# Gate and merge phase of the mixer: projection order, per-group softmax statistics, and the tile tags that hold gates and mixed outputs

A Trainium2 kernel in Tile, reviewed for correctness before it was run.

## The reference

~~~python
import jax, jax.numpy as jnp
from jax import lax
import numpy as np
D_MODEL = 1024
BATCH = 1
SEQ = 512
DEPTH = 2
HEAD_DIM = 64
DIL_PAIRS = ((128, 1), (512, 4), (2048, 16))
N_DIL_GROUPS = len(DIL_PAIRS)
DIL_HEADS_PER_GROUP = 4
DIL_HEADS = N_DIL_GROUPS * DIL_HEADS_PER_GROUP
SB_HEADS = 4
DIL_WIDTH = DIL_HEADS * HEAD_DIM
SB_WIDTH = SB_HEADS * HEAD_DIM
DIL_OUT_WIDTH = DIL_HEADS_PER_GROUP * HEAD_DIM
N_BRANCHES = 2
IN_COLS = 3 * DIL_WIDTH + 3 * SB_WIDTH + N_BRANCHES * D_MODEL
D_FF = 2816
CONV_WIDTH = 3
ROPE_THETA = 500000.0
ROPE_DIM = HEAD_DIM // 4
Q_BLOCK = 128
NORM_EPS = 1e-5
MAX_POS_OFFSET = 4096
MASK_VALUE = -1e30
kernel_name = "hybrid_dilated_stickbreaking_convffn"
def rms_norm(x, gain):
    xf = x.astype(jnp.float32)
    xf = xf * lax.rsqrt(jnp.mean(xf * xf, axis=-1, keepdims=True) + NORM_EPS)
    return (xf * gain.astype(jnp.float32)).astype(x.dtype)
def rope_tables(positions, dtype):
    inv_freq = ROPE_THETA ** (-jnp.arange(0, ROPE_DIM, 2, dtype=jnp.float32) / ROPE_DIM)
    ang = positions.astype(jnp.float32)[..., None] * inv_freq
    return (jnp.cos(ang)[:, :, None, None, :].astype(dtype),
            jnp.sin(ang)[:, :, None, None, :].astype(dtype))
def apply_partial_rope(x, cos, sin):
    half = ROPE_DIM // 2
    x1, x2, rest = x[..., :half], x[..., half:ROPE_DIM], x[..., ROPE_DIM:]
    return jnp.concatenate([x1 * cos - x2 * sin, x2 * cos + x1 * sin, rest], axis=-1)
def dilated_attention(q, k, v):
    b, s = q.shape[0], q.shape[1]
    n_blocks = s // Q_BLOCK
    scale = HEAD_DIM ** -0.5
    qs = [q[:, :, g] for g in range(N_DIL_GROUPS)]
    ks = [k[:, :, g] for g in range(N_DIL_GROUPS)]
    vs = [v[:, :, g] for g in range(N_DIL_GROUPS)]
    def block(t0):
        t = t0 + jnp.arange(Q_BLOCK)
        outs, lses = [], []
        for g, (window, dil) in enumerate(DIL_PAIRS):
            n_keys = window // dil + 1
            idx = t[:, None] - dil * jnp.arange(n_keys)[None, :]
            valid = idx >= 0
            idx = jnp.maximum(idx, 0)
            qg = lax.dynamic_slice_in_dim(qs[g], t0, Q_BLOCK, axis=1)
            kg = ks[g][:, idx]
            vg = vs[g][:, idx]
            sc = jnp.einsum('bqhd,bqkhd->bhqk', qg, kg).astype(jnp.float32) * scale
            sc = jnp.where(valid[None, None], sc, MASK_VALUE)
            m = jnp.max(sc, axis=-1, keepdims=True)
            p = jnp.exp(sc - m)
            den = jnp.sum(p, axis=-1)
            o = jnp.einsum('bhqk,bqkhd->bqhd', p, vg.astype(jnp.float32))
            o = o / jnp.transpose(den, (0, 2, 1))[..., None]
            outs.append(o)
            lses.append(m[..., 0] + jnp.log(den))
        o_all = jnp.stack(outs, axis=0)
        w = jax.nn.softmax(jnp.stack(lses, axis=0), axis=0)
        w = jnp.transpose(w, (0, 1, 3, 2))[..., None]
        return jnp.sum(w * o_all, axis=0).astype(q.dtype)
    out = lax.map(block, jnp.arange(n_blocks) * Q_BLOCK)
    return jnp.moveaxis(out, 0, 1).reshape(b, s, DIL_OUT_WIDTH)
def stick_breaking_attention(q, k, v):
    b, s = q.shape[0], q.shape[1]
    n_blocks = s // Q_BLOCK
    scale = HEAD_DIM ** -0.5
    key_pos = jnp.arange(s)
    def block(t0):
        qb = lax.dynamic_slice_in_dim(q, t0, Q_BLOCK, axis=1)
        z = jnp.einsum('bqhd,bkhd->bhqk', qb, k).astype(jnp.float32) * scale
        t = t0 + jnp.arange(Q_BLOCK)
        causal = key_pos[None, :] < t[:, None]
        log_keep = jnp.where(causal, jax.nn.log_sigmoid(-z), 0.0)
        suffix = lax.cumsum(log_keep, axis=3, reverse=True) - log_keep
        attn = jnp.where(causal, jnp.exp(jax.nn.log_sigmoid(z) + suffix), 0.0)
        return jnp.einsum('bhqk,bkhd->bqhd', attn, v.astype(jnp.float32)).astype(q.dtype)
    out = lax.map(block, jnp.arange(n_blocks) * Q_BLOCK)
    return jnp.moveaxis(out, 0, 1).reshape(b, s, SB_WIDTH)
def conv_ffn(h, w_up, conv_w, conv_b, w_down):
    up = h @ w_up
    a, bval = up[..., :D_FF], up[..., D_FF:]
    a = lax.conv_general_dilated(a, conv_w[:, None, :].astype(a.dtype), window_strides=(1,),
                                 padding=((CONV_WIDTH - 1, 0),),
                                 dimension_numbers=('NWC', 'WIO', 'NWC'),
                                 feature_group_count=D_FF) + conv_b
    return (jax.nn.silu(a) * bval) @ w_down
def setup_inputs(seed: int = 0) -> dict:
    key = jax.random.key(seed)
    ks = jax.random.split(key, 16)
    f32 = jnp.float32
    nrm = lambda k, shape, s: jax.random.normal(k, shape, f32) * s
    x = jax.random.normal(ks[0], (BATCH, SEQ, D_MODEL), f32)
    offset = jax.random.randint(ks[1], (BATCH, 1), 0, MAX_POS_OFFSET, dtype=jnp.int32)
    positions = offset + jnp.arange(SEQ, dtype=jnp.int32)[None, :]
    return {
        "x": x,
        "positions": positions,
        "norm_mix": 1.0 + nrm(ks[2], (DEPTH, D_MODEL), 0.05),
        "w_in": nrm(ks[3], (DEPTH, D_MODEL, IN_COLS), D_MODEL ** -0.5),
        "b_gate": nrm(ks[4], (DEPTH, N_BRANCHES * D_MODEL), 0.1),
        "w_proj_a": nrm(ks[5], (DEPTH, DIL_OUT_WIDTH, D_MODEL), DIL_OUT_WIDTH ** -0.5),
        "w_proj_b": nrm(ks[6], (DEPTH, SB_WIDTH, D_MODEL), SB_WIDTH ** -0.5),
        "w_out": nrm(ks[7], (DEPTH, D_MODEL, D_MODEL), D_MODEL ** -0.5),
        "norm_ffn": 1.0 + nrm(ks[8], (DEPTH, D_MODEL), 0.05),
        "w_up": nrm(ks[9], (DEPTH, D_MODEL, 2 * D_FF), D_MODEL ** -0.5),
        "conv_w": nrm(ks[10], (DEPTH, CONV_WIDTH, D_FF), CONV_WIDTH ** -0.5),
        "conv_b": nrm(ks[11], (DEPTH, D_FF), 0.02),
        "w_down": nrm(ks[12], (DEPTH, D_FF, D_MODEL), D_FF ** -0.5),
        "norm_final": 1.0 + nrm(ks[13], (D_MODEL,), 0.05),
    }
def reference(x, positions, norm_mix, w_in, b_gate, w_proj_a, w_proj_b, w_out,
              norm_ffn, w_up, conv_w, conv_b, w_down, norm_final):
    b, s, _ = x.shape
    cos, sin = rope_tables(positions, x.dtype)
    splits = np.cumsum([DIL_WIDTH, DIL_WIDTH, DIL_WIDTH, SB_WIDTH, SB_WIDTH, SB_WIDTH]).tolist()
    for l in range(DEPTH):
        h = rms_norm(x, norm_mix[l])
        proj = h @ w_in[l]
        dq, dk, dv, sq, sk, sv, gate_logits = jnp.split(proj, splits, axis=-1)
        dshape = (b, s, N_DIL_GROUPS, DIL_HEADS_PER_GROUP, HEAD_DIM)
        dq = apply_partial_rope(dq.reshape(dshape), cos, sin)
        dk = apply_partial_rope(dk.reshape(dshape), cos, sin)
        dv = dv.reshape(dshape)
        sshape = (b, s, SB_HEADS, HEAD_DIM)
        y_a = dilated_attention(dq, dk, dv) @ w_proj_a[l]
        y_b = stick_breaking_attention(sq.reshape(sshape), sk.reshape(sshape), sv.reshape(sshape)) @ w_proj_b[l]
        gates = jax.nn.sigmoid(gate_logits + b_gate[l])
        mixed = gates[..., :D_MODEL] * y_a + gates[..., D_MODEL:] * y_b
        x = x + mixed @ w_out[l]
        h = rms_norm(x, norm_ffn[l])
        x = x + conv_ffn(h, w_up[l], conv_w[l], conv_b[l], w_down[l])
    return rms_norm(x, norm_final)
_drawn_inputs = setup_inputs
def setup_inputs(seed=0):
    import zlib
    import numpy as np
    out = dict(_drawn_inputs(seed))
    spreads = {}
    factors = {'b_gate': 2.758, 'conv_b': 4.159}
    for name, (base, spread) in spreads.items():
        noise = np.random.default_rng([zlib.crc32(name.encode()), seed]).standard_normal(out[name].shape)
        drawn = base * np.exp(spread * noise) if base else spread * noise
        out[name] = __import__('jax').numpy.asarray(drawn.astype(out[name].dtype))
    for name, factor in factors.items():
        out[name] = (out[name] * factor).astype(out[name].dtype)
    return out
~~~

## The kernel before

This version passed the check below.

~~~python
import math
from contextlib import ExitStack, nullcontext
import numpy as np
import concourse.bass as bass
import concourse.tile as tile
from concourse import mybir
from concourse._compat import with_exitstack
F32 = mybir.dt.float32
F32R = mybir.dt.float32r
BF16 = mybir.dt.bfloat16
I32 = mybir.dt.int32
AF = mybir.ActivationFunctionType
ALU = mybir.AluOpType
AX = mybir.AxisListType
PSUM = bass.MemoryType.PSUM
L = 2
T = 512
D = 1024
KD = 8
FF = 2816
MF = 22
EPS = 1e-5
NEG = -1e30
GROUPS = (4, 4, 4, 4, 3, 3)
ND = 4
V_PAIRS = ((11, 6), (7, 8))
NRING = 12
NG = 12
NVT = 8
NB = 32
NRAW = 5
H = (slice(0, 256), slice(256, 512))
LNEXP = "natural_log_exp_and_others"
MIX_ORDER = (("gate", 0), ("gate", 1), ("gate", 2), ("p", 0), ("gate", 3), ("p", 1), ("p", 2), ("p", 3))
CONVS = {0: (0, 1, 2, 3), 1: (4, 5)}
RB_K = 5
SS_M, RB_M = 1, 7
NV = 120
MAGIC = 12582912.0
PI_LO = 3.1415925
C_ID, C_M0, C_M2, C_TRI, C_STR, C_INV, C_SGN = 0, 128, 384, 512, 640, 768, 769
C_N = 770
SHUF = [i + 8 if i % 16 < 8 else i - 8 for i in range(32)]
def ffn_order():
    out, prev, g0 = [], None, 0
    for n in GROUPS:
        for i in range(n):
            out.append(("up", g0, n, g0 + i))
            if prev:
                out += [("dn", *prev, c) for c in range(4 * i // n, 4 * (i + 1) // n)]
        prev, g0 = (g0, n), g0 + n
    return out + [("dn", *prev, c) for c in range(2)]
def weight_plan():
    plan = []
    c256 = lambda c: [(256 * c, 256 * c + 256)]
    v = [("in", range(KD), c256(a) + c256(b)) for a, b in V_PAIRS]
    plan.append(v[0])
    for c in (9, 10):
        plan.append(("in", range(KD), c256(c)))
    plan.append(v[1])
    for c in (0, 3, 1, 4, 2, 5):
        plan.append(("in", range(KD), c256(c)))
    for what, mp in MIX_ORDER:
        if what == "gate":
            plan.append(("in", range(KD), c256(12 + mp)))
            plan.append(("in", range(KD), c256(16 + mp)))
        else:
            plan.append(("p", range(4), c256(mp)))
    for c in range(4):
        plan.append(("out", range(KD), c256(c)))
    for what, g0, n, c in ffn_order():
        if what == "up":
            plan.append(("up", range(KD), [(128 * c, 128 * c + 128), (FF + 128 * c, FF + 128 * c + 128)]))
        elif g0 + n < MF:
            plan.append(("dn", range(g0, g0 + n), c256(c)))
        else:
            plan.append(("dn", range(g0, g0 + n), [(512 * c, 512 * c + 512)]))
    return plan
def plan_cols(p):
    return len(p[1]) * sum(b - a for a, b in p[2])
def shape_constants():
    c = np.zeros((128, C_N), np.float32)
    p = np.arange(128)[:, None]
    f = np.arange(128)[None, :]
    c[:, C_ID:C_ID + 128] = p == f
    c[:, C_M0:C_M0 + 128] = np.where(f >= p, 0.0, NEG)
    c[:, C_M0 + 128:C_M0 + 256] = np.where(f <= p, 0.0, NEG)
    c[:, C_M2:C_M2 + 128] = np.where((f <= p) & (p % 4 == f % 4), 0.0, NEG)
    c[:, C_TRI:C_TRI + 128] = np.where(p >= f, -1.0, 0.0)
    c[:, C_STR:C_STR + 128] = np.where(p < f, 0.0, NEG)
    inv = [float.fromhex(h) for h in ("0x1.0p+0", "0x1.8d275ep-3", "0x1.34119p-5", "0x1.ddee9cp-8",
                                      "0x1.72ba44p-10", "0x1.1f91fp-12", "0x1.be2188p-15", "0x1.5a0f4ep-17")]
    for r in range(128):
        c[r, C_INV] = inv[r % 8]
        c[r, C_SGN] = -1.0 if r % 16 < 8 else 1.0
    return c
@with_exitstack
def trunk(ctx: ExitStack, tc: tile.TileContext, xt_d, pos_d, cst_d, vec_d, w_d, out_d):
    nc = tc.nc
    V, S, G, PE = nc.vector, nc.scalar, nc.gpsimd, nc.tensor
    one = ctx.enter_context(tc.tile_pool(name="one", bufs=1))
    wp = ctx.enter_context(tc.tile_pool(name="wp", bufs=3))
    sp = ctx.enter_context(tc.tile_pool(name="sp", bufs=1))
    tp = ctx.enter_context(tc.tile_pool(name="tp", bufs=2))
    dp = ctx.enter_context(tc.tile_pool(name="dp", bufs=1, space=bass.MemoryType.DRAM))
    pa = ctx.enter_context(tc.tile_pool(name="pa", bufs=4, space=PSUM))
    pt = ctx.enter_context(tc.tile_pool(name="pt", bufs=4, space=PSUM))
    cnt = [0]
    def nm(s):
        cnt[0] += 1
        return f"{s}_{cnt[0]}"
    def slot(name, dt=F32):
        return sp.tile([128, 512], dt, tag="g", name=nm(name), bufs=NG)
    def vslot(name, dt=F32):
        return sp.tile([128, 512], dt, tag="v", name=nm(name), bufs=NVT)
    def vslot_r(name):
        return vslot(name, F32R)
    def bslot(name, dt=F32):
        return sp.tile([128, 512], dt, tag="b", name=nm(name), bufs=NB)
    def bslot_r(name):
        return bslot(name, F32R)
    def scratch(name, dt=F32):
        return temp(name, dt, bufs=4, tag="S")
    def temp(name, dt=F32, bufs=None, shape=(128, 512), tag=None):
        return tp.tile(list(shape), dt, tag=tag or name, name=nm(name), bufs=bufs)
    def acc():
        return pa.tile([128, 512], F32, tag="acc", name=nm("acc"))
    def att(name):
        return pt.tile([128, 512], F32, tag="att", name=nm(name))
    cst = one.tile([128, C_N], F32, name="cst")
    vec = one.tile([128, L * NV + 8], F32, name="vec")
    nc.scalar.dma_start(vec, vec_d)
    pre = S.preload_act_table_set(LNEXP)
    x_dram = dp.tile([128, KD, T], F32, name="x_dram")
    def x_tiles():
        return [sp.tile([128, 2, T], F32, tag="x", name=nm("x"), bufs=4) for _ in range(4)]
    xp = x_tiles()
    x = [xp[k // 2][:, k % 2] for k in range(KD)]
    nc.sync.dma_start(xp[0][:, 0], xt_d[:, 0])
    ident = cst[:, C_ID:C_ID + 128]
    ones = one.tile([128, 128], F32, name="ones")
    V.memset(ones, 1.0)
    eps_t = one.tile([128, 1], F32, name="eps_t")
    V.memset(eps_t, EPS)
    half_pi = one.tile([128, 1], F32, name="half_pi")
    V.memset(half_pi, math.pi / 2)
    Ct = one.tile([128, T], F32, name="Ct")
    St = one.tile([128, T], F32, name="St")
    def rope_tables(after):
        pf = temp("pf", tag="s1")
        V.tensor_copy(pf[0:1], pos[0:1])
        ps = att("pos")
        PE.matmul(ps, ones[0:1], pf[0:1], start=True, stop=True)
        ang = temp("t1", tag="s1")
        V.tensor_scalar(ang, ps, cst[:, C_INV:C_INV + 1], None, op0=ALU.mult)
        kf = temp("t2", tag="ss")
        V.tensor_scalar(kf, ang, 1.0 / (2 * math.pi), MAGIC, op0=ALU.mult, op1=ALU.add)
        V.tensor_scalar(kf, kf, -MAGIC, None, op0=ALU.add)
        c1 = 6.28125
        c2 = float(np.float32(np.round((2 * math.pi - c1) * 2.0 ** 20) / 2.0 ** 20))
        c3 = 2 * math.pi - c1 - c2
        for c in (c1, c2, c3):
            V.scalar_tensor_tensor(ang, kf, -c, ang, op0=ALU.mult, op1=ALU.add)
        V.tensor_scalar(ang, ang, PI_LO, -PI_LO, op0=ALU.min, op1=ALU.max)
        ab = temp("t3", tag="ss")
        with tc.issue_after(after):
            S.activation(ab, ang, AF.Abs)
        S.activation(St, ang, AF.Sin)
        last = S.activation(Ct, ab, AF.Sin, bias=half_pi, scale=-1.0)
        V.tensor_scalar(St, St, cst[:, C_SGN:C_SGN + 1], None, op0=ALU.mult)
        return preload(last)
    def nat(ap):
        return ap.rearrange("p (i r) -> p r i", r=4)
    def per(ap):
        return ap.rearrange("p (r i) -> p r i", r=4)
    def norm_split(k, gcol, st):
        h, lo = bslot_r("xh"), bslot_r("xl")
        g = vec[:, gcol + k:gcol + k + 1]
        S.activation(h, x[k], AF.Copy, scale=g)
        V.scalar_tensor_tensor(lo, x[k], g, h.bitcast(F32), op0=ALU.mult, op1=ALU.subtract)
        st["x", k] = (h, lo)
    def slot_r(name):
        return slot(name, F32R)
    def sq_sum(k, st):
        a = st.setdefault("a", [])
        if k < 2:
            a.append(scratch("sqa"))
            S.activation(a[k], x[k], AF.Square)
        else:
            q = temp("sq", tag="ta")
            S.activation(q, x[k], AF.Square)
            (V if k % 2 else G).tensor_tensor(a[k % 2], a[k % 2], q, ALU.add)
    def preload(after):
        with tc.issue_after(after.ins):
            return S.preload_act_table_set(LNEXP)
    last_nv = [None]
    def r_cols(sums, n, pre):
        ps = att("ss")
        for i, a in enumerate(sums):
            for c in range(n):
                PE.matmul(ps[:, c:c + 1], a[:, 128 * c:128 * c + 128], ones[:, 0:1], start=i + c == 0,
                          stop=i == len(sums) - 1, skip_group_check=True)
        v, y, t = (temp(w, shape=(128, 8))[:, :n] for w in ("nv", "ny", "nt"))
        last_nv[0] = V.tensor_scalar(v, ps[:, :n], 1.0 / D, EPS, op0=ALU.mult, op1=ALU.add)
        with tc.issue_after(pre.ins):
            S.activation(y, v, AF.Ln)
        S.activation(y, y, AF.Exp, scale=-0.5)
        V.scalar_tensor_tensor(t, y, -0.5, v, op0=ALU.mult, op1=ALU.mult)
        V.tensor_tensor(t, t, y, ALU.mult)
        V.scalar_tensor_tensor(y, t, 1.5, y, op0=ALU.add, op1=ALU.mult)
        return y
    last_row = [None]
    last_b = []
    def r_rows(y, n):
        rp = att("rb")
        for b in range(n):
            last_row[0] = PE.transpose(rp[:, 128 * b:128 * b + 128], y[:, b:b + 1].to_broadcast([128, 128]), ident)
        return rp
    def rsq(st, pre):
        y = r_cols(st["a"], 4, pre)
        r = one.tile([128, T], F32, tag="rbc", name=nm("rbc"), bufs=1)
        rbc = S.activation(r, r_rows(y, 4), AF.Copy)
        return r, y, rbc
    wpos = [0]
    plan = weight_plan()
    offs = np.cumsum([0] + [plan_cols(p) for p in plan])
    def wraw(what, between=None):
        l, i = divmod(wpos[0], len(plan))
        wpos[0] += 1
        assert plan[i][0] == what
        n, out = plan_cols(plan[i]), []
        for c in range(0, n, 1024):
            e = min(n, c + 1024)
            raw = wp.tile([128, 1024], F32, tag="raw", name=nm("raw"), bufs=NRAW)
            o = int(offs[i]) + c
            if between and c == 0:
                nc.sync.dma_start(raw[:, :512], w_d[l, :, o:o + 512])
                between(0)
                nc.sync.dma_start(raw[:, 512:], w_d[l, :, o + 512:o + 1024])
            else:
                nc.sync.dma_start(raw[:, :e - c], w_d[l, :, o:o + e - c])
            if between:
                between(c // 1024 + 1)
            out += [raw[:, a:min(a + 512, e - c)] for a in range(0, e - c, 512)]
        return out, len(plan[i][1])
    def wsplit(src, n=512):
        hi = wp.tile([128, 512], F32R, tag="w", name=nm("hi"), bufs=NRING)
        lo = wp.tile([128, 512], F32R, tag="w", name=nm("lo"), bufs=NRING)
        S.activation(hi[:, :n], src, AF.Copy)
        V.tensor_tensor(lo[:, :n], src, hi[:, :n].bitcast(F32), ALU.subtract)
        return hi, lo
    def wchunk(what, raw=None):
        raw, nk = raw or wraw(what)
        parts = [wsplit(a, a.shape[1]) for a in raw]
        def get(m, k):
            i = m * nk + k
            return [t[:, i % 4 * 128:i % 4 * 128 + 128] for t in parts[i // 4]]
        return get
    def proj(ps, w, xs, m, k0=0, cols=slice(0, T), after=None):
        n = len(xs)
        ps = ps[:, cols]
        for k in range(n):
            h, lo = xs[k][0][:, cols], xs[k][1][:, cols]
            a, b = w(m, k0 + k)
            with tc.issue_after(after[0]) if after and k >= after[1] else nullcontext():
                PE.matmul(ps, a, h, start=k == 0, stop=False)
                PE.matmul(ps, a, lo, start=False, stop=False)
                last = PE.matmul(ps, b, h, start=False, stop=k == n - 1)
        return last
    def split(src, mk, name):
        h, lo = mk(name + "h"), mk(name + "l")
        S.activation(h, src, AF.Copy)
        V.tensor_tensor(lo, src, h.bitcast(F32), ALU.subtract)
        return h, lo
    def vproj(raw, xs, rt, evict):
        ps = [acc() for _ in range(4)]
        for k in range(KD):
            hi, lo = wsplit(raw[k])
            ops = [(b, x, w) for x, w in ((0, hi), (1, hi), (0, lo)) for b in range(4)]
            if k == KD - 1:
                ops.sort(key=lambda o: o[0])
            for i, (b, x, w) in enumerate(ops):
                PE.matmul(ps[b], xs[k][x][:, 128 * b:128 * b + 128], w, start=k == 0 and x == 0 and w is hi,
                          stop=k == KD - 1 and w is lo)
        for b in range(4):
            S.activation(evict(b), ps[b], AF.Copy, scale=rt[:, b:b + 1])
    def by_residue(src, b, dst):
        for r in range(4):
            (nc.sync if r % 2 else nc.scalar).dma_start(dst[r][32 * b:32 * b + 32], src[r::4])
    def rope(q, k, perm):
        v = nat if perm else lambda a: a
        p = per if perm else lambda a: a
        parts = [(16 * (4 * a + 2 * i + j), o[i][64 * j:64 * j + 16]) for a, o in enumerate((q, k)) for i in range(2)
                 for j in range(2)]
        o, t = temp("rot", bufs=1), temp("rott", bufs=1)
        for c, src in parts:
            nc.sync.dma_start(o[c:c + 16], src)
        V.stream_shuffle(t, o, SHUF)
        V.tensor_tensor(p(t), p(t), v(St), ALU.mult)
        V.tensor_tensor(p(o), p(o), v(Ct), ALU.mult)
        V.tensor_tensor(o, o, t, ALU.add)
        for c, dst in parts:
            nc.sync.dma_start(dst, o[c:c + 16])
    def b_ops(hk, BT, eng=G):
        def pair(n, k, src, dst, c):
            hi, lo = dst[0][:, c], dst[1][:, c]
            S.activation(hi, src, AF.Copy)
            last_b.append(V.tensor_tensor(lo, src, hi.bitcast(F32), ALU.subtract))
            if n:
                BT[n, k] = hi, lo
        def plain(k):
            t = bslot_r("Bh"), bslot_r("Bl")
            pair(None, k, hs[k], t, slice(0, T))
            for j in range(2):
                BT[f"{1 + k // 4}{j + 1}", k % 4] = [a[:, H[j]] for a in t]
        tu = [temp("T", tag="s1") for _ in range(2)]
        hs = []
        for k in range(KD):
            hs.append(hk(k))
            if k < 4:
                if k % 2 == 0:
                    t = bslot_r("Bh"), bslot_r("Bl")
                pair("11", k, hs[k][:, H[0]], t, H[k % 2])
        q = {(i, j, k): hs[4 * i + k][:, H[j]] for i in range(2) for j in range(2) for k in range(4)}
        yield
        for n, d, a, b in (("1", (0, 0), (0, 1), (0, 0)), ("2", None, (1, 1), (0, 0)), ("3", (0, 1), (1, 1), (0, 1)),
                           ("4", None, (1, 0), None)):
            if n == "4":
                for k in range(4, KD):
                    plain(k)
            for k in range(4):
                if k % 2 == 0:
                    t = bslot_r("Bh"), bslot_r("Bl")
                t2 = tu[k // 2][:, H[k % 2]]
                o = q[(*d, k)] if d else t2
                eng.tensor_tensor(o, q[(*a, k)], q[(*b, k)] if b else t2, ALU.subtract)
                pair(n, k, o, t, H[k % 2])
            if n in ("2", "3"):
                yield
        yield
    def sprod(ps, w, BT, n, start):
        a, b = w
        for k in range(4):
            hi, lo = BT[n, k]
            c = slice(128 * k, 128 * k + 128)
            PE.matmul(ps, a[:, c], hi, start=start and k == 0, stop=False, skip_group_check=True)
            PE.matmul(ps, a[:, c], lo, start=False, stop=False, skip_group_check=True)
            PE.matmul(ps, b[:, c], hi, start=False, stop=k == 3, skip_group_check=True)
    def strassen(raw, BT, out, v=lambda a: a):
        a11, a12, a21, a22 = raw
        X, Y, Z, W = (acc()[:, 0:256] for _ in range(4))
        S1 = temp("ss")
        s1 = temp("s1")
        p1, U2 = s1[:, H[0]], s1[:, H[1]]
        G.tensor_tensor(S1, a21, a22, ALU.add)
        sprod(X, wsplit(a11), BT, "11", True)
        S.activation(p1, X, AF.Copy)
        G.tensor_tensor(a21, a11, a21, ALU.subtract)
        V.tensor_tensor(a11, S1, a11, ALU.subtract)
        sprod(Y, wsplit(a11), BT, "2", True)
        V.tensor_tensor(U2, Y, p1, ALU.add)
        sprod(Z, wsplit(S1), BT, "1", True)
        V.tensor_tensor(p1, Z, U2, ALU.add)
        sprod(W, wsplit(a21), BT, "3", True)
        V.tensor_tensor(out(1, 1), v(W), v(p1), ALU.add)
        sprod(X, wsplit(a12), BT, "21", False)
        S.activation(out(0, 0), v(X), AF.Copy)
        G.tensor_tensor(a11, a12, a11, ALU.subtract)
        sprod(Z, wsplit(a11), BT, "22", False)
        V.tensor_tensor(out(0, 1), v(Z), v(U2), ALU.add)
        sprod(W, wsplit(a22), BT, "4", False)
        V.tensor_tensor(out(1, 0), v(W), v(U2), ALU.add)
    def bc(ap, n):
        return ap[:, None, :].to_broadcast([128, n, ap.shape[1]])
    def dil_unit(q, k, vv, us, kbs, mask, mst, dst, num):
        nu, nb = len(us), len(kbs) // len(us)
        W, n = nb * 128, 2 * nu
        u0 = us[0]
        nps = att("num").rearrange("p (n t) -> p n t", n=4)
        pTs = []
        pss = [att("qk") for _ in range(2)]
        for i in range(n):
            u, k0 = us[i // 2], kbs[i // 2 * nb] * 128
            for j in range(2):
                rows = slice(64 * j, 64 * j + 64)
                PE.matmul(pss[j][:, i * W:(i + 1) * W], q[i % 2][rows, u * 128:(u + 1) * 128], k[i % 2][rows, k0:k0 + W],
                          start=True, stop=True)
        for j in range(2):
            sc = scratch("sc")
            scv = sc[:, :n * W].rearrange("p (n w) -> p n w", n=n)
            V.scalar_tensor_tensor(scv, pss[j][:, :n * W].rearrange("p (n w) -> p n w", n=n), 0.125, bc(mask, n),
                                   op0=ALU.mult, op1=ALU.add)
            mj = mst[:, u0:u0 + nu, j::2]
            V.tensor_reduce(mj, scv.rearrange("p (a i) w -> p a i w", i=2), AX.X, ALU.max)
            ng = temp("ng", shape=(128, 4))
            V.tensor_scalar(ng[:, :n].rearrange("p (a i) -> p a i", i=2), mj, -1.0, None, op0=ALU.mult)
            ptp = att("pt").rearrange("p (n t) -> p n t", n=4)
            for i in range(n):
                S.activation(scv[:, i], scv[:, i], AF.Exp, bias=ng[:, i:i + 1],
                             accum_out=dst[:, us[i // 2], 2 * (i % 2) + j:2 * (i % 2) + j + 1])
                for b in range(nb):
                    PE.transpose(ptp[:, i * nb + b], scv[:, i, b * 128:(b + 1) * 128], ident)
            pT = temp("pT", shape=(128, 514), bufs=3, tag="au")[:, 0:512].rearrange("p (n t) -> p n t", n=4)
            S.activation(pT[:, :n * nb], ptp[:, :n * nb], AF.Copy)
            pTs.append(pT)
        for i in range(n):
            for b in range(nb):
                for j in range(2):
                    h = 2 * (i % 2) + j
                    PE.matmul(nps[64 * j:64 * j + 64, i], vv[kbs[i // 2 * nb + b]][:, h * 64:(h + 1) * 64],
                              pTs[j][:, i * nb + b], start=b == 0, stop=b == nb - 1, skip_group_check=True)
        for pr in range(2):
            S.activation(num[pr][:, u0 * 128:(u0 + nu) * 128].rearrange("p (a t) -> p a t", a=nu), nps[:, pr:n:2],
                         AF.Copy)
    def sb_pair(q, k, vv, pr):
        pv = att("pv")
        R = [None, None]
        Rs = [None, None]
        for i in (3, 2, 1, 0):
            n = T - 128 * i
            zs = []
            for j in range(2):
                r0 = 64 * j
                z = att("z")[:, :n]
                PE.matmul(z, k[pr][r0:r0 + 64, i * 128:(i + 1) * 128], q[pr][r0:r0 + 64, i * 128:], start=True,
                          stop=False, skip_group_check=True)
                zs.append(z)
            for j in range(2):
                PE.matmul(zs[j][:, :128], id_b, str_b, start=False, stop=False, skip_group_check=True)
            As = []
            for j in range(2):
                z = zs[j]
                e = temp("e", tag="ta")[:, :n]
                S.activation(e, z, AF.Abs)
                S.activation(e, e, AF.Exp, scale=-1.0)
                S.activation(e, e, AF.Ln, bias=1.0)
                s = scratch("sp")[:, :n]
                V.scalar_tensor_tensor(s, z, 0.0, e, op0=ALU.max, op1=ALU.add)
                sh, sl = slot_r("sh")[:, :n], slot_r("sl")[:, :n]
                S.activation(sh, s, AF.Copy)
                V.tensor_tensor(sl, s, sh.bitcast(F32), ALU.subtract)
                PE.matmul(z, tri, sh, start=False, stop=False, skip_group_check=True)
                PE.matmul(z, tri, sl, start=False, stop=i == 3, skip_group_check=True)
                if i < 3:
                    rh, rl = R[j]
                    PE.matmul(z[:, 128:], neg1, rh, start=False, stop=False, skip_group_check=True)
                    PE.matmul(z[:, 128:], neg1, rl, start=False, stop=True, skip_group_check=True)
                a = temp("A", tag="tb")[:, :n]
                S.activation(a, z, AF.Exp)
                As.append(a)
                if i == 3:
                    R[j] = (sh, sl)
                elif i:
                    G.tensor_tensor(s[:, 128:], s[:, 128:], Rs[j], ALU.add)
                    rh = temp("rh", F32R, shape=(128, 514), bufs=3, tag="au")[:, :n]
                    rl = slot_r("rl")[:, :n]
                    S.activation(rh, s, AF.Copy)
                    V.tensor_tensor(rl, s, rh.bitcast(F32), ALU.subtract)
                    R[j] = (rh, rl)
                Rs[j] = s
            for j in range(2):
                h = 2 * pr + j
                PE.matmul(pv[64 * j:64 * j + 64, i * 128:], vv[i][:, h * 64:(h + 1) * 64], As[j],
                          start=i == 3, stop=i == 0, skip_group_check=True)
        return split(pv, slot_r, "yb")
    vcol = lambda l: l * NV
    st = {}
    def load_x(i):
        if i == 0:
            nc.sync.dma_start(xp[0][:, 1], xt_d[:, 1])
        elif i < 4:
            nc.sync.dma_start(xp[i], xt_d[:, 2 * i:2 * i + 2])
    first = wraw("in", load_x)
    nc.sync.dma_start(cst, cst_d)
    pos = temp("pos", I32, tag="ss")
    nc.sync.dma_start(pos[0:1], pos_d)
    for k in range(KD):
        norm_split(k, vcol(0), st)
        sq_sum(k, st)
    tri = one.tile([128, 128], F32R, name="tri")
    V.tensor_copy(tri, cst[:, C_TRI:C_TRI + 128])
    neg1 = one.tile([128, 128], F32R, name="neg1")
    V.tensor_scalar(neg1, ones, -1.0, None, op0=ALU.mult)
    id_b = one.tile([128, 128], BF16, name="id_b")
    V.tensor_copy(id_b, ident)
    str_b = one.tile([128, 128], BF16, name="str_b")
    V.tensor_copy(str_b, cst[:, C_STR:C_STR + 128])
    def final_out(j, rp, tiles):
        for i in tiles:
            o = slot("o").rearrange("p (k t) -> p k t", k=2)
            V.tensor_tensor(o, xp[i][:, :, H[j]], rp[:, None, :].to_broadcast([128, 2, 256]), ALU.mult)
            (nc.sync if i % 2 else nc.scalar).dma_start(out_d[:, 2 * i:2 * i + 2, H[j]], o)
    for l in range(L):
        b0 = vcol(l)
        c_ffn, c_bg, c_cw, c_cb = b0 + 8, b0 + 16, b0 + 32, b0 + 98
        xs = [st["x", k] for k in range(KD)]
        r, rt, rbc = rsq(st, pre)
        va, vb = ([vslot("v") for _ in range(4)] for _ in range(2))
        vproj((first or wraw("in"))[0], xs, rt, lambda b: va[b])
        first = None
        def sb_qk(sc, late):
            w = wchunk("in")
            o = []
            for m in range(2):
                ps = acc()
                proj(ps, w, xs, m)
                t = slot("sbq")
                V.scalar_tensor_tensor(t, ps, sc, r, op0=ALU.mult, op1=ALU.mult)
                o.append(t)
            return o
        q = sb_qk(0.125, False)
        kk = sb_qk(1.0, True)
        stg = {}
        def stage(b):
            stg[b] = scratch("stg")
            return stg[b]
        vproj(wraw("in")[0], xs, rt, stage)
        for b in range(4):
            by_residue(stg[b], b, vb)
        vv = [t[:, 0:256] for t in va]
        if l == 0:
            rope_tables(rbc.ins)
        yb = [sb_pair(q, kk, vv, pr) for pr in range(2)]
        def hx(k):
            V.scalar_tensor_tensor(x[k], x[k], vec[:, b0 + k:b0 + k + 1], r, op0=ALU.mult, op1=ALU.mult)
            return x[k]
        BT = {}
        for _ in b_ops(hx, BT):
            pass
        gqk = {}
        gv = [[t[:, 256:512] for t in va]] + [[t[:, 256 * g:256 * g + 256] for t in vb] for g in range(2)]
        def group_qk(g, i):
            perm = g > 0
            if g < 2:
                o = sp.tile([128, 2, T], F32, tag="x", name=nm("qk"), bufs=4)
                o = [o[:, i] for i in range(2)]
            else:
                o = [bslot("qk") for _ in range(2)]
            if perm:
                strassen(wraw("in")[0], BT, lambda i, j: per(o[i])[:, :, 64 * j:64 * j + 64], nat)
            else:
                strassen(wraw("in")[0], BT, lambda i, j: o[i][:, H[j]])
            gqk[g, i] = o
            if i:
                rope(gqk[g, 0], o, perm)
        mst, dst = ([temp(f"{n}{g}", shape=(128, 4, 4)) for g in range(3)] for n in ("mst", "dst"))
        num = [[slot("num") for _ in range(2)] for _ in range(3)]
        tri_m = cst[:, C_M0 + 128:C_M0 + 256]
        def units(g, us):
            a = (gqk[g, 0], gqk[g, 1], gv[g])
            o = (mst[g], dst[g], num[g])
            if g:
                dil_unit(*a, us, us, cst[:, C_M2:C_M2 + 128] if g == 2 else tri_m, *o)
            else:
                for u in us:
                    dil_unit(*a, (u,), (u - 1, u) if u else (0,), cst[:, C_M0:C_M0 + 256] if u else tri_m, *o)
        group_qk(0, 0)
        group_qk(0, 1)
        for g in range(3):
            units(g, (0, 1))
            if g < 2:
                group_qk(g + 1, 0)
            units(g, (2, 3))
            if g < 2:
                group_qk(g + 1, 1)
        ml = temp("ml", shape=(128, 3, 2, 16))
        for g in range(3):
            dflat, mflat = dst[g].rearrange("p a b -> p (a b)"), mst[g].rearrange("p a b -> p (a b)")
            ld = temp("ld", shape=(128, 16))
            S.activation(ld, dflat, AF.Ln)
            V.tensor_copy(ml[:, g, 0], mflat)
            V.tensor_tensor(ml[:, g, 1], mflat, ld, ALU.add)
        m0 = temp("m0", shape=(128, 4, 2, 4))
        for j in range(2):
            V.tensor_copy(m0[:, :, j], ml[:, 0, j].rearrange("p (b h) -> p b h", b=4))
        ps = att("tr0")
        for b in range(4):
            PE.transpose(ps[0:8, b * 128:(b + 1) * 128], m0[:, b].rearrange("p a b -> p (a b)"), ident)
        rows = scratch("rows")
        V.tensor_copy(per(rows[0:8]), nat(ps[0:8]))
        ps = att("tr1")
        for u in range(4):
            PE.transpose(ps[:, u * 8:(u + 1) * 8], rows[0:8, u * 128:(u + 1) * 128], ident[0:8, 0:8])
        for j in range(2):
            V.tensor_copy(ml[:, 0, j].rearrange("p (b h) -> p b h", b=4),
                          ps[:, :32].rearrange("p (b j h) -> p b j h", b=4, j=2)[:, :, j])
        mx = temp("mx", shape=(128, 16))
        V.tensor_tensor(mx, ml[:, 0, 1], ml[:, 1, 1], ALU.max)
        V.tensor_tensor(mx, mx, ml[:, 2, 1], ALU.max)
        ex = temp("ex", shape=(128, 3, 2, 16))
        mxb = mx[:, None, :].to_broadcast([128, 6, 16])
        V.tensor_tensor(ex.rearrange("p g j n -> p (g j) n"), ml.rearrange("p g j n -> p (g j) n"), mxb, ALU.subtract)
        last_exp = S.activation(ex, ex, AF.Exp)
        sm = temp("sm", shape=(128, 16))
        V.tensor_tensor(sm, ex[:, 0, 1], ex[:, 1, 1], ALU.add)
        V.tensor_tensor(sm, sm, ex[:, 2, 1], ALU.add)
        V.reciprocal(sm, sm)
        V.tensor_tensor(ex[:, :, 0], ex[:, :, 0], sm[:, None, :].to_broadcast([128, 3, 16]), ALU.mult)
        uu = {}
        for pr in range(2):
            for g in (1, 2, 0):
                e = scratch("uu")
                u4 = ex[:, g, 0].rearrange("p (u h) -> p u h", h=4)[:, :, 2 * pr:2 * pr + 2]
                u4 = u4[:, :, :, None].to_broadcast([128, 4, 2, 64])
                ev = e.rearrange("p (u h c) -> p u h c", u=4, h=2)
                if g == 2:
                    S.activation(ev, u4, AF.Copy)
                else:
                    V.tensor_copy(ev, u4)
                uu[g, pr] = e
        ya = []
        for pr in range(2):
            a = slot("ya")
            for g in (1, 2, 0):
                ps = att("ub")
                for u in range(4):
                    PE.transpose(ps[:, u * 128:(u + 1) * 128], uu[g, pr][:, u * 128:(u + 1) * 128], ident)
                n = num[g][pr]
                if g == 1:
                    V.tensor_tensor(a, ps, n, ALU.mult)
                else:
                    t = temp("t0", tag="ta")
                    if g == 2:
                        V.tensor_tensor(t, ps, n, ALU.mult)
                        V.tensor_tensor(a, a, t, ALU.add)
                    else:
                        V.tensor_tensor(per(t), per(ps), nat(n), ALU.mult)
                        b_ = temp("t1", tag="tb")
                        V.tensor_tensor(nat(b_), per(a), per(t), ALU.add)
            ya.append(split(b_, slot_r, "ya"))
        gts, mixed = {}, []
        def gates(mp):
            if mp in (1, 2):
                o = [sp.tile([128, 2, T], F32, tag="x", name=nm("gp"), bufs=4) for _ in range(2)]
                gt = [o[i // 2][:, i % 2] for i in range(4)]
            else:
                gt = [slot("gp") if mp == 3 else sp.tile([128, 512], F32, tag="g0", name=nm("gp"), bufs=4) for _ in range(4)]
            for br in range(2):
                strassen(wraw("in")[0], BT, lambda i, j: gt[2 * br + i][:, H[j]])
                for j in range(2):
                    t = gt[2 * br + j]
                    c = c_bg + 8 * br + 2 * mp + j
                    with tc.issue_after(last_exp.ins):
                        last = S.activation(t, t, AF.Sigmoid, bias=vec[:, c:c + 1])
            gts[mp] = gt
            return last
        def merge(mp):
            w, gt = wchunk("p"), gts[mp]
            for j in range(2):
                for br, y in enumerate((ya, yb)):
                    ps = att("yp")
                    proj(ps, w, y, j, k0=2 * br)
                    V.tensor_tensor(gt[2 * br + j], ps, gt[2 * br + j], ALU.mult)
                V.tensor_tensor(gt[j], gt[j], gt[2 + j], ALU.add)
                mixed.append(split(gt[j], vslot_r if mp < 2 else bslot_r, "mx"))
        for what, mp in MIX_ORDER:
            if what == "gate":
                last_act = gates(mp)
            else:
                merge(mp)
            if (what, mp) == ("gate", 2):
                xp = x_tiles()
                for i in range(4):
                    nc.sync.dma_start(xp[i], (x_dram if l else xt_d)[:, 2 * i:2 * i + 2])
                    x[2 * i:2 * i + 2] = [xp[i][:, 0], xp[i][:, 1]]
        st = {}
        pre = preload(last_act)
        for m in range(KD):
            if m % 2 == 0:
                w = wchunk("out")
            ps = acc()
            proj(ps, w, mixed, m % 2)
            V.tensor_tensor(x[m], ps, x[m], ALU.add)
            norm_split(m, c_ffn, st)
            sq_sum(m, st)
        xs = [st["x", k] for k in range(KD)]
        r, rt, rbc = rsq(st, pre)
        BT = {}
        def hk(k):
            h = (vslot if k < NVT else slot)("h")
            V.scalar_tensor_tensor(h, x[k], vec[:, c_ffn + k:c_ffn + k + 1], r, op0=ALU.mult, op1=ALU.mult)
            return h
        stage = b_ops(hk, BT, V)
        ups = {}
        def up(m):
            if m < ND:
                au = sp.tile([128, 512], F32, tag="g0", name=nm("au"), bufs=4)
                gt = scratch("gt")
                w = wchunk("up")
                for j, (o, ps) in enumerate(((au, acc()), (gt, acc()))):
                    proj(ps, w, xs, j, after=(last_row[0].ins, 0 if m else RB_K) if m + j and m < 2 else None)
                    V.tensor_tensor(o, ps, r, ALU.mult)
            else:
                gt = temp("gt", tag="tb")
                au = temp("au", shape=(128, 514), bufs=3)
                strassen(wraw("up")[0], BT, lambda i, j: (gt if i else au)[:, H[j]])
            ups[m] = au, gt
        def conv(m):
            au, gt = ups[m]
            cw = [vec[:, c_cw + 22 * j + m:c_cw + 22 * j + m + 1] for j in range(3)]
            cv = temp("cv", tag="ta")
            S.activation(cv, au[:, 0:512], AF.Identity, scale=cw[2], bias=vec[:, c_cb + m:c_cb + m + 1])
            with tc.issue_after(last_b[-1].ins) if m < ND else nullcontext():
                V.scalar_tensor_tensor(cv[:, 1:512], au[:, 0:511], cw[1], cv[:, 1:512], op0=ALU.mult, op1=ALU.add)
            V.scalar_tensor_tensor(cv[:, 2:512], au[:, 0:510], cw[0], cv[:, 2:512], op0=ALU.mult, op1=ALU.add)
            last = S.activation(cv, cv, AF.Silu)
            V.tensor_tensor(gt, gt, cv, ALU.mult)
            gs[m] = split(gt, vslot_r if m % 4 == 3 else slot_r, "g")
            return last
        st, gs = {}, {}
        for what, g0, n, c in ffn_order():
            if what == "up":
                if c < ND:
                    next(stage)
                up(c)
                if c == ND - 1:
                    for _ in stage:
                        pass
                elif c >= ND:
                    for m in CONVS.get(c - ND, (c,)):
                        last_act = conv(m)
                continue
            ys = [gs[m] for m in range(g0, g0 + n)]
            if g0 + n < MF:
                w = wchunk("dn")
                for j in range(2):
                    m = 2 * c + j
                    ps = att("dn")
                    proj(ps, w, ys, j)
                    V.tensor_tensor(x[m], ps, x[m], ALU.add)
                continue
            if c == 0:
                pre = preload(last_act)
                ws = []
            ws.append(wchunk("dn"))
            if l + 1 < L:
                for m in range(4 * c, 4 * c + 4):
                    ps = att("dn")
                    proj(ps, ws[c], ys, m % 4)
                    V.tensor_tensor(x[m], ps, x[m], ALU.add)
                    if m % 2:
                        nc.scalar.dma_start(x_dram[:, m - 1:m + 1], xp[m // 2])
                    norm_split(m, vcol(l + 1), st)
                    sq_sum(m, st)
            elif c == 1:
                g = L * NV
                for j in range(2):
                    sums = []
                    for m in range(KD):
                        ps, xm = att("dn"), x[m][:, H[j]]
                        last = proj(ps, ws[m // 4], ys, m % 4, cols=H[j])
                        V.tensor_tensor(xm, ps[:, H[j]], xm, ALU.add)
                        q = (scratch("sqa") if m == 0 else temp("sq", tag="ta"))[:, 0:256]
                        S.activation(q, xm, AF.Square)
                        S.activation(xm, xm, AF.Copy, scale=vec[:, g + m:g + m + 1])
                        if m in (0, KD - 1):
                            sums.append(q)
                        else:
                            (G if m in (2, 4) else V).tensor_tensor(sums[0], sums[0], q, ALU.add)
                        if j and m in (SS_M, RB_M):
                            with tc.issue_after(last.ins):
                                if m == SS_M:
                                    y = r_cols(prev, 2, pre)
                                else:
                                    rp = r_rows(y, 2)[:, 0:256]
                                    final_out(0, rp, range(2))
                    prev = sums
                y = r_cols(sums, 2, pre)
                with tc.issue_after(last_nv[0].ins):
                    final_out(0, rp, (2, 3))
                final_out(1, r_rows(y, 2)[:, 0:256], range(4))
def kernel(x, positions, norm_mix, w_in, b_gate, w_proj_a, w_proj_b, w_out, norm_ffn, w_up, conv_w, conv_b, w_down,
           norm_final):
    import concourse.bacc as _bacc
    import concourse.tile as _tile
    from concourse import mybir as _mybir
    from concourse.bass_utils import run_bass_kernel_spmd as _run
    A = np.asarray
    con = np.ascontiguousarray
    cols = lambda a: A(a).reshape(-1, 128).T
    vec = np.concatenate(
        [b for l in range(L) for b in (cols(A(norm_mix)[l]), cols(A(norm_ffn)[l]), cols(A(b_gate)[l]),
                                       cols(A(conv_w)[l]), cols(A(conv_b)[l]))] + [cols(norm_final)], axis=1)
    mats = {"in": A(w_in), "p": np.concatenate([A(w_proj_a), A(w_proj_b)], axis=1), "out": A(w_out), "up": A(w_up),
            "dn": A(w_down)}
    def chunk(name, ks, rng):
        w = mats[name].reshape(L, -1, 128, mats[name].shape[2])[:, ks.start:ks.stop]
        w = np.concatenate([w[..., a:b] for a, b in rng], axis=3)
        if len(rng) == 2 and name == "in":
            return w.transpose(0, 2, 1, 3).reshape(L, 128, -1)
        w = w.reshape(L, len(ks), 128, -1, 128)
        return w.transpose(0, 2, 3, 1, 4).reshape(L, 128, -1)
    arrays = {
        "xt": con(A(x).reshape(T, KD, 128).transpose(2, 1, 0)),
        "pos": con(A(positions).reshape(1, T)),
        "cst": shape_constants(),
        "vec": con(vec),
        "w": con(np.concatenate([chunk(*p) for p in weight_plan()], axis=2)),
    }
    nc = _bacc.Bacc("TRN2", target_bir_lowering=False, num_devices=1, dynamic_dma_scratch_size=512)
    args = [nc.dram_tensor(f"in_{n}_dram", a.shape, _mybir.dt.from_np(a.dtype), kind="ExternalInput").ap()
            for n, a in arrays.items()]
    out = nc.dram_tensor("out_0_dram", (128, KD, T), F32, kind="ExternalOutput").ap()
    with _tile.TileContext(nc, schedule_with_timeline_sim=True) as tc:
        trunk(tc, *args, out)
    r = _run(nc, [{f"in_{n}_dram": a for n, a in arrays.items()}], core_ids=[0])
    return con(r.results[0]["out_0_dram"].transpose(2, 1, 0)).reshape(1, T, D)
~~~

## The change

The change runs all four gate projections back to back, so the tensor engine has independent work while the dilated-softmax weights are computed. The sigmoids move into the merge step, which takes the stick-breaking branch first. Each dilated group's max and log-sum statistics are now computed as soon as that group's units finish, and each broadcast weight tile is built just before its transposes. Gate 3 moves to the `v` tag, all mixed outputs move to the `b` tag, and the residual reload is placed after the merges that free its tiles.

~~~diff
--- before.py
+++ after.py
@@ -30,9 +30,9 @@
 NB = 32
 NRAW = 5
 H = (slice(0, 256), slice(256, 512))
 LNEXP = "natural_log_exp_and_others"
-MIX_ORDER = (("gate", 0), ("gate", 1), ("gate", 2), ("p", 0), ("gate", 3), ("p", 1), ("p", 2), ("p", 3))
+MIX_ORDER = (("gate", 0), ("gate", 1), ("gate", 2), ("gate", 3), ("p", 1), ("p", 2), ("p", 0), ("p", 3))
 CONVS = {0: (0, 1, 2, 3), 1: (4, 5)}
 RB_K = 5
 SS_M, RB_M = 1, 7
 NV = 120
@@ -553,8 +553,31 @@
                 dil_unit(*a, us, us, cst[:, C_M2:C_M2 + 128] if g == 2 else tri_m, *o)
             else:
                 for u in us:
                     dil_unit(*a, (u,), (u - 1, u) if u else (0,), cst[:, C_M0:C_M0 + 256] if u else tri_m, *o)
+        ml = temp("ml", shape=(128, 3, 2, 16))
+        def stats(g):
+            mflat = mst[g].rearrange("p a b -> p (a b)")
+            ld = temp("ld", shape=(128, 16))
+            S.activation(ld, dst[g].rearrange("p a b -> p (a b)"), AF.Ln)
+            if g:
+                V.tensor_copy(ml[:, g, 0], mflat)
+                V.tensor_tensor(ml[:, g, 1], mflat, ld, ALU.add)
+                return
+            m0 = temp("m0", shape=(128, 4, 2, 4))
+            b4 = lambda t: t.rearrange("p (b h) -> p b h", b=4)
+            V.tensor_copy(m0[:, :, 0], b4(mflat))
+            V.tensor_tensor(m0[:, :, 1], b4(mflat), b4(ld), ALU.add)
+            ps = att("tr0")
+            for b in range(4):
+                PE.transpose(ps[0:8, b * 128:(b + 1) * 128], m0[:, b].rearrange("p a b -> p (a b)"), ident)
+            rows = scratch("rows")
+            V.tensor_copy(per(rows[0:8]), nat(ps[0:8]))
+            ps = att("tr1")
+            for u in range(4):
+                PE.transpose(ps[:, u * 8:(u + 1) * 8], rows[0:8, u * 128:(u + 1) * 128], ident[0:8, 0:8])
+            for j in range(2):
+                V.tensor_copy(b4(ml[:, 0, j]), ps[:, :32].rearrange("p (b j h) -> p b j h", b=4, j=2)[:, :, j])
         group_qk(0, 0)
         group_qk(0, 1)
         for g in range(3):
             units(g, (0, 1))
@@ -562,29 +585,9 @@
                 group_qk(g + 1, 0)
             units(g, (2, 3))
             if g < 2:
                 group_qk(g + 1, 1)
-        ml = temp("ml", shape=(128, 3, 2, 16))
-        for g in range(3):
-            dflat, mflat = dst[g].rearrange("p a b -> p (a b)"), mst[g].rearrange("p a b -> p (a b)")
-            ld = temp("ld", shape=(128, 16))
-            S.activation(ld, dflat, AF.Ln)
-            V.tensor_copy(ml[:, g, 0], mflat)
-            V.tensor_tensor(ml[:, g, 1], mflat, ld, ALU.add)
-        m0 = temp("m0", shape=(128, 4, 2, 4))
-        for j in range(2):
-            V.tensor_copy(m0[:, :, j], ml[:, 0, j].rearrange("p (b h) -> p b h", b=4))
-        ps = att("tr0")
-        for b in range(4):
-            PE.transpose(ps[0:8, b * 128:(b + 1) * 128], m0[:, b].rearrange("p a b -> p (a b)"), ident)
-        rows = scratch("rows")
-        V.tensor_copy(per(rows[0:8]), nat(ps[0:8]))
-        ps = att("tr1")
-        for u in range(4):
-            PE.transpose(ps[:, u * 8:(u + 1) * 8], rows[0:8, u * 128:(u + 1) * 128], ident[0:8, 0:8])
-        for j in range(2):
-            V.tensor_copy(ml[:, 0, j].rearrange("p (b h) -> p b h", b=4),
-                          ps[:, :32].rearrange("p (b j h) -> p b j h", b=4, j=2)[:, :, j])
+            stats(g)
         mx = temp("mx", shape=(128, 16))
         V.tensor_tensor(mx, ml[:, 0, 1], ml[:, 1, 1], ALU.max)
         V.tensor_tensor(mx, mx, ml[:, 2, 1], ALU.max)
         ex = temp("ex", shape=(128, 3, 2, 16))
@@ -595,27 +598,19 @@
         V.tensor_tensor(sm, ex[:, 0, 1], ex[:, 1, 1], ALU.add)
         V.tensor_tensor(sm, sm, ex[:, 2, 1], ALU.add)
         V.reciprocal(sm, sm)
         V.tensor_tensor(ex[:, :, 0], ex[:, :, 0], sm[:, None, :].to_broadcast([128, 3, 16]), ALU.mult)
-        uu = {}
-        for pr in range(2):
-            for g in (1, 2, 0):
-                e = scratch("uu")
-                u4 = ex[:, g, 0].rearrange("p (u h) -> p u h", h=4)[:, :, 2 * pr:2 * pr + 2]
-                u4 = u4[:, :, :, None].to_broadcast([128, 4, 2, 64])
-                ev = e.rearrange("p (u h c) -> p u h c", u=4, h=2)
-                if g == 2:
-                    S.activation(ev, u4, AF.Copy)
-                else:
-                    V.tensor_copy(ev, u4)
-                uu[g, pr] = e
         ya = []
         for pr in range(2):
             a = slot("ya")
             for g in (1, 2, 0):
                 ps = att("ub")
+                e = scratch("uu")
+                u4 = ex[:, g, 0].rearrange("p (u h) -> p u h", h=4)[:, :, 2 * pr:2 * pr + 2]
+                V.tensor_copy(e.rearrange("p (u h c) -> p u h c", u=4, h=2),
+                              u4[:, :, :, None].to_broadcast([128, 4, 2, 64]))
                 for u in range(4):
-                    PE.transpose(ps[:, u * 128:(u + 1) * 128], uu[g, pr][:, u * 128:(u + 1) * 128], ident)
+                    PE.transpose(ps[:, u * 128:(u + 1) * 128], e[:, u * 128:(u + 1) * 128], ident)
                 n = num[g][pr]
                 if g == 1:
                     V.tensor_tensor(a, ps, n, ALU.mult)
                 else:
@@ -627,43 +622,44 @@
                         V.tensor_tensor(per(t), per(ps), nat(n), ALU.mult)
                         b_ = temp("t1", tag="tb")
                         V.tensor_tensor(nat(b_), per(a), per(t), ALU.add)
             ya.append(split(b_, slot_r, "ya"))
-        gts, mixed = {}, []
+        gts, mixed = {}, {}
         def gates(mp):
             if mp in (1, 2):
                 o = [sp.tile([128, 2, T], F32, tag="x", name=nm("gp"), bufs=4) for _ in range(2)]
                 gt = [o[i // 2][:, i % 2] for i in range(4)]
             else:
-                gt = [slot("gp") if mp == 3 else sp.tile([128, 512], F32, tag="g0", name=nm("gp"), bufs=4) for _ in range(4)]
+                gt = [vslot("gp") if mp else sp.tile([128, 512], F32, tag="g0", name=nm("gp"), bufs=4) for _ in range(4)]
             for br in range(2):
                 strassen(wraw("in")[0], BT, lambda i, j: gt[2 * br + i][:, H[j]])
+            gts[mp] = gt
+        def merge(mp):
+            w, gt = wchunk("p"), gts[mp]
+            for br, y in ((1, yb), (0, ya)):
                 for j in range(2):
                     t = gt[2 * br + j]
                     c = c_bg + 8 * br + 2 * mp + j
                     with tc.issue_after(last_exp.ins):
                         last = S.activation(t, t, AF.Sigmoid, bias=vec[:, c:c + 1])
-            gts[mp] = gt
-            return last
-        def merge(mp):
-            w, gt = wchunk("p"), gts[mp]
-            for j in range(2):
-                for br, y in enumerate((ya, yb)):
                     ps = att("yp")
                     proj(ps, w, y, j, k0=2 * br)
-                    V.tensor_tensor(gt[2 * br + j], ps, gt[2 * br + j], ALU.mult)
+                    V.tensor_tensor(t, ps, t, ALU.mult)
+            for j in range(2):
                 V.tensor_tensor(gt[j], gt[j], gt[2 + j], ALU.add)
-                mixed.append(split(gt[j], vslot_r if mp < 2 else bslot_r, "mx"))
+                mixed[2 * mp + j] = split(gt[j], bslot_r, "mx")
+            return last
         for what, mp in MIX_ORDER:
             if what == "gate":
-                last_act = gates(mp)
+                gates(mp)
             else:
-                merge(mp)
-            if (what, mp) == ("gate", 2):
+                last_act = merge(mp)
+            if (what, mp) == ("p", 2):
                 xp = x_tiles()
                 for i in range(4):
                     nc.sync.dma_start(xp[i], (x_dram if l else xt_d)[:, 2 * i:2 * i + 2])
                     x[2 * i:2 * i + 2] = [xp[i][:, 0], xp[i][:, 1]]
+        mixed = [mixed[k] for k in range(KD)]
         st = {}
         pre = preload(last_act)
         for m in range(KD):
             if m % 2 == 0:
~~~

## The check

The check is the build for the chip, then a run in the instruction-level simulator with its race detector on. The run must end, and the outputs must be finite and agree with the reference within bounds. The ways it can end:

A. it passes
B. a data race: two accesses to the same memory (SBUF, PSUM or DRAM) that nothing orders, a PSUM bank conflict among them
C. a semaphore race: a wait that different increments can meet, or an increment or clear that is not ordered with a wait and can change what the wait sees
D. deadlock or hang: instructions wait on each other for ever, whether the build finds the cycle, the simulator stops, or the run times out
E. NaN or inf turns up in an output or on the way
F. wrong values: finite, but they differ from the reference by more than the check allows
G. a read of memory that was never written or still holds another tile's data, or an access out of bounds
H. the build refuses the kernel: no space, an operand or instruction that the hardware rules do not allow, or a check of the builder such as low-precision accumulation
I. the chip stops the program with an error

## The review, before the run

The riskiest area is slot accounting, since several tiles changed tag or lifetime.

**Tag `b` (32 slots).** This deserves the least trust.
- `b_ops` holds 28: "11" takes 4, "1" to "4" take 16, and the plain halves take 8.
- Group 2's `qk` takes 4, so the ring is full during the gates.
- `split(gt[j], bslot_r, "mx")` now takes 4 per merge, 16 in all.
- Merge 1 fits in group 2's `qk` slots, which are free because `ya` depends on `num[2]`.
- Merges 2, 0 and 3 take 12 BT slots. BT's last reader is gate 3, and every gate now precedes every merge.
- `norm_split` then takes 16 during the output projection: 16 + 16 = 32, an exact fit even if all were live together.
- The FFN's "11" tiles need `r`, hence every output projection, which frees all of `mixed`. The FFN's "4" stage still waits for `xs` to be freed by `up(3)`, as before. There is no cycle.

**Tag `v` (8).**
- `va` and `vb` fill it. Gate 3's 4 `gp` tiles reuse slots freed when the dilated units finish.
- The FFN's 8 `h` tiles need those 4 back, and merge 3 releases them before `r` can exist.

**Tag `x` (4).**
- The write order is group 0 `qk`, group 1 `qk`, gate 1, gate 2, then the reloaded `xp`, as before.
- The reload at `("p", 2)` is traced after merges 1 and 2, the only readers of those gate tiles. Nothing reads `x` between the old and new places.

**Tag `g` (12).** `yb` 4, `num` 6 and `a` 1 make 11. `yah` takes the twelfth, and `yal` takes a freed `num` or `a` slot. Gate 3 no longer uses this tag, so pressure falls.

**Tag `g0` (4).** Gate 0 is held until merge 0. The FFN `au` tiles come later.

**Tags `S` and `att` (4 each).**
- `rows`, `tr0` and `tr1` now fall between the units of groups 0 and 1. Their chain is `Ln`, `m0`, `tr0`, `rows`, `tr1`, and none of it waits on a later tile.
- Each `uu` is freed by its own four transposes.

**Ring `w` (12).** Each merge chunk takes two hi/lo pairs, 4 slots. Up to three chunks can wait for `ya`, which needs no weight slot.

**Weights.** The host packing and `wraw` both follow `weight_plan()`, so 1, 2, 0, 3 agrees on both sides. `k0=2 * br` still gives `ya` rows 0–1 and `yb` rows 2–3. `mixed` is keyed by `2 * mp + j` and then listed in order of `k`, so the new merge order does not permute the contraction.

**Statistics.**
- `stats(g)` follows both `units` calls of its group, so all of `mst[g]` and `dst[g]` is written.
- For group 0, the two writes to `m0[:, :, 0]` and `m0[:, :, 1]` cover the tile, with the same layout as before.
- `ml[:, 0]` gets both halves from `tr1`, so `ex` reads nothing unwritten.

**Broadcast.** `V.tensor_copy` of the 4×2×64 broadcast was already used for groups 0 and 1. Group 2 now takes the same form.

**Activation tables.** `last` in `merge` is the br 0, j 1 sigmoid. Gate 3's br 1 sigmoids depend on a later Strassen product, so the scheduler could issue them after the `LNEXP` preload. The Trainium skill's page "ScalarE: Activation LUTs" says a back-end pass puts a load before each activation that needs one. The kernel already relies on that for Sigmoid, Sin and Silu, none of which is preloaded. The cost would be extra loads, not wrong values.

**Ordering.** The in-place sigmoid, multiply and add act on tracked tiles, and PSUM reads follow complete `proj` groups. No manual semaphores are introduced. `issue_after(last_exp.ins)` points backwards, and neither `last_exp` nor what it depends on waits for a slot that is freed only behind these sigmoids, so it forms no cycle here.

**Numerics and operands.** The products and final addition are unchanged. Each new vector op reads at most one PSUM tensor. SBUF footprints per tag are unchanged.

Chances: A 90%, B 1%, C 1%, D 4%, E 0.5%, F 1.5%, G 0.5%, H 1%, I 0.5%.

Forecast: A

## The result

The version passed the check. It also gave the right result on a Trainium2 chip.

## An earlier try

An earlier version of this change was refused by the build:

~~~text
AssertionError: matmul: the stationary operand (lhsT) lowers to [[96, 128], [1, 2], [0, 64]], which must be a [K, M] pattern with exactly one free dimension (got 3 dims including the partition dim); slice or rearrange lhsT so its free dims merge (the compiler back end: "RHS AP can only have one free dimension")
  line 799, in kernel: trunk(tc, *args, out)
  line 609, in trunk: PE.transpose(ps[:, u * 128:(u + 1) * 128],
~~~

From that version to this one:

~~~diff
--- before.py
+++ after.py
@@ -604,10 +604,12 @@
             a = slot("ya")
             for g in (1, 2, 0):
                 ps = att("ub")
+                e = scratch("uu")
+                u4 = ex[:, g, 0].rearrange("p (u h) -> p u h", h=4)[:, :, 2 * pr:2 * pr + 2]
+                V.tensor_copy(e.rearrange("p (u h c) -> p u h c", u=4, h=2),
+                              u4[:, :, :, None].to_broadcast([128, 4, 2, 64]))
                 for u in range(4):
-                    c = 4 * u + 2 * pr
-                    PE.transpose(ps[:, u * 128:(u + 1) * 128],
-                                 ex[:, g, 0, c:c + 2][:, :, None].to_broadcast([128, 2, 64]), ident)
+                    PE.transpose(ps[:, u * 128:(u + 1) * 128], e[:, u * 128:(u + 1) * 128], ident)
                 n = num[g][pr]
                 if g == 1:
                     V.tensor_tensor(a, ps, n, ALU.mult)
~~~

## Which parts matter

Each of these was run through the same check:

- the change without its part at lines 34 to 34 (from `MIX_ORDER = (("gate", 0), ("gate", 1), ("gate", 2), ("p", 0), ("gate",`) of the kernel before: passed the check
- the change without its part at lines 557 to 586 (from `group_qk(0, 0)`) of the kernel before: passed the check

## Why

**Transpose operand.** This is the one place where a run shows a failure nearby. The earlier try gave the transpose `ex[:, g, 0, c:c + 2][:, :, None].to_broadcast([128, 2, 64])`. The build refused it, because `[[96, 128], [1, 2], [0, 64]]` has two free dimensions that do not merge. The final version writes the same repetition into SBUF with `V.tensor_copy(e.rearrange("p (u h c) -> p u h c", u=4, h=2),` and transposes `e[:, u * 128:(u + 1) * 128]`, which has one free dimension of step 1, the same slice pattern that the kernel before transposed from `uu[g, pr]`. A broadcast as such is not refused. `r_rows` transposes `y[:, b:b + 1].to_broadcast([128, 128])`, whose free side is a single dimension of step 0, and that passed in the kernel before.

**Tag `b`, 32 slots.** `b_ops` holds 28 tiles and group 2's `qk` holds 4, so the ring is full until group 2's units release `qk`. All 16 `mx` tiles are now `bslot_r`. Merge 1 fits into the 4 `qk` slots. The other 12 need BT slots, whose last reader is gate 3, and the new order traces gate 3 before every merge. Then 16 `mixed` tiles and 16 `norm_split` tiles would fit the ring even if all were live together.

The run that kept the old `MIX_ORDER` with the rest of the change also passed. There merge 0 precedes gate 3 and takes 4 tiles, so 28 + 4 still fits. Gate-first order is therefore not what makes the change build.

**Tag `v`, 8 slots.** Gate 3 takes 4, which suits the `mx` tiles having left this tag. Had the old `vslot_r if mp < 2` stayed, 4 gate tiles and 8 `mx` tiles would have asked for 8 slots. Whether the scheduler would have found an order is not run.

**Keyed `mixed`.** The merges run 1, 2, 0, 3, but `proj` pairs `xs[k]` with weight block `k`. The lines `mixed[2 * mp + j] = split(...)` and `mixed = [mixed[k] for k in range(KD)]` restore the order. Keeping `append` under the new order would have paired activations with the wrong rows of `w_out` and given finite wrong values (not run). The run with the old order does not test this, since list and dictionary agree there. The full version does.

**Residual reload.** Gates 1 and 2 sit in the four `x` slots. The reload now follows `("p", 2)`, after both merges that read them. Those merges precede that point in both orders that were run.

**Statistics.** `stats(g)` is called after both `units` calls of its group, so `mst[g]` and `dst[g]` are complete. For group 0, both halves of `m0` are written before the transposes, and `ml[:, 0]` is filled from `tr1`. With the old block kept in place of this part, the check also passed, so moving the statistics earlier is not needed for correctness. Calling `stats(g)` between the two `units` calls would have read `dst` columns not yet written (not run).

**Sigmoids in the merge.** Each acts in place on a tracked tile, followed by the multiply on the same tile, so Tile orders the two. `issue_after(last_exp.ins)` points backwards and forms no cycle.

**Not settled.** No run shows how much slack any ring has, in which order the scheduler placed the preload against gate 3's branch-1 sigmoids, or whether the new order is faster.

## On a chip

This version also gave the right result on a Trainium2 chip, so for that run the correctness of the result is not open. One point a simulator pass might have left open is the table load: the Trainium skill's page "ScalarE: Activation LUTs" says a function missing from the active set yields wrong, smooth values without a fault, and that a back-end pass normally prevents this. Whether the simulator models that case is not shown.

## The review in hindsight

The forecast was right. The step that decided it was the slot ledger, above all "16 + 16 = 32, an exact fit" for tag `b`, together with the remark that every gate now precedes every merge. The line on `mixed` being keyed and then listed in order of `k` closed the likeliest way to wrong values.

One gap is small. The review's "Broadcast" paragraph checked the `V.tensor_copy` pattern but did not mention the operand of the transposes that follow, a line the diff also touches, though it changes only the tile's name there and keeps the slice that passed in the kernel before. The earlier try shows that this operand is where the build did refuse a neighbouring form. `e[:, u * 128:(u + 1) * 128]` is plainly a single step-1 free dimension, so one line would have closed it.

The ledger also leans on gate-first order for tag `b`. The run with the old order shows that this is not necessary: 28 + 4 fits as well.

## What to carry to other kernels

When a change moves tiles between tags, recount each touched ring at its fullest point and name the last reader that frees each slot; an exact fit need not fail, but the count alone does not rule out a deadlock, so check as well that no such reader waits on the tile that needs its slot. When a loop's order is permuted, check that whatever it collects is put back in contraction order. A broadcast used as the stationary operand must collapse to one free dimension, so a pattern such as `[1, 2], [0, 64]` has to be sliced into single-dimension operands or written out to SBUF first.
